# A change to a kernel

A Trainium2 kernel in raw Bass. Each change is traced through the code before it is run; then its result is given, and at the end why.

## The inputs

From the reference program:

~~~python
D_MODEL = 1024
BATCH = 1
SEQ = 256
DEPTH = 2
GRID_W = 64
CTX_LEN = 256
F_GROUPS = 4
F_GROUP_DIM = D_MODEL // 8
F_WIDTH = F_GROUPS * F_GROUP_DIM
HEAD_DIM = 64
N_HEADS = (D_MODEL // 2) // HEAD_DIM
N_KV_HEADS = N_HEADS // 4
GQ = N_HEADS // N_KV_HEADS
Q_WIDTH = N_HEADS * HEAD_DIM
KV_WIDTH = N_KV_HEADS * HEAD_DIM
KV_START = F_WIDTH + Q_WIDTH
MIX_IN = F_WIDTH + Q_WIDTH + 2 * KV_WIDTH
MIX_OUT = F_WIDTH + Q_WIDTH
Q_BLOCK = 128
ROPE_THETA = 10000.0
AXIS_ROT_DIM = HEAD_DIM // 2
ATTN_SCALE = HEAD_DIM ** -0.5
D_INNER = 2 * D_MODEL
SSM_HEAD_DIM = 64
N_SSM_HEADS = D_INNER // SSM_HEAD_DIM
N_GROUPS = 4
HEADS_PER_GROUP = N_SSM_HEADS // N_GROUPS
D_STATE = 128
D_CONV = 5
CONV_PAD = D_CONV // 2
CONV_DIM = D_INNER + 2 * N_GROUPS * D_STATE
SSM_IN = D_INNER + CONV_DIM + 2 * N_SSM_HEADS
CHUNK = 128
DT_MIN = 0.001
DT_MAX = 0.1
A_MIN = 1.0
A_MAX = 16.0
D_FF = 2816
N_EXPERTS = 8
TOP_K = 2
D_FF_EXPERT = 3584
N_EVEN = (DEPTH + 1) // 2
N_ODD = DEPTH // 2
~~~

The reference program's inputs, by name, type and shape:

~~~text
x: float32 [1, 256, 1024]
c: float32 [1, 1024]
ctx: float32 [1, 256, 1024]
c_ctx: float32 [1024]
ada_w: float32 [2, 1024, 6144]
ada_b: float32 [2, 6144]
norm_w: float32 [2, 4, 1024]
mix_in_w: float32 [1, 1024, 1280]
q_norm_w: float32 [1, 64]
k_norm_w: float32 [1, 64]
mix_out_w: float32 [1, 1024, 1024]
ffn_gu_w: float32 [1, 1024, 5632]
ffn_down_w: float32 [1, 2816, 1024]
ssm_in_w: float32 [1, 1024, 5184]
ssm_conv_w: float32 [1, 5, 3072]
ssm_conv_b: float32 [1, 3072]
ssm_dt_bias: float32 [1, 2, 32]
ssm_a_log: float32 [1, 2, 32]
ssm_d: float32 [1, 32]
ssm_norm_w: float32 [1, 2048]
ssm_out_w: float32 [1, 2048, 1024]
router_w: float32 [1, 1024, 8]
moe_gu_w: float32 [1, 8, 1024, 7168]
moe_down_w: float32 [1, 8, 3584, 1024]
~~~

## The kernel

This version passes the check below. Parts that the changes do not touch are left out, as marked.

~~~python
from contextlib import ExitStack
import numpy as np
import concourse.bass as bass
from concourse import mybir
P = 128
D_MODEL = 1024
SEQ = 256
CTX_LEN = 256
GRID_W = 64
F_GROUPS = 4
F_GROUP_DIM = D_MODEL // 8
F_WIDTH = F_GROUPS * F_GROUP_DIM
# ... lines 13 to 122 left out
LOAD_NO = {key: i for i, key in enumerate(LOADS)}
def place_loads():
    place, before, count, owner = [], [], [0] * KEPT_SLOTS, {}
# ... lines 126 to 176 left out
def build(nc, A, out):
    es = ExitStack()
    with es:
        def sb(name, shape, dt=F32):
            return es.enter_context(nc.sbuf_tensor(name, shape, dt))
        def sem(name):
            return es.enter_context(nc.semaphore(name))
        bank = [es.enter_context(nc.psum_tensor(f"bank{i}", [P, 512], F32)) for i in range(8)]
# ... lines 185 to 191 left out
        xres = sb("xres", [P, 2, D_MODEL])
# ... lines 193 to 200 left out
        rstd = sb("rstd", [P, 32])
# ... lines 202 to 310 left out
        yout = v3(o0.take(2 * D_MODEL), 2)
        mgrow = [o0.take(D_MODEL) for _ in range(2)][::-1]
        mptmp = o0.take(D_MODEL)
        mt32, mt32b = o0.take(D_MODEL), o0.take(D_MODEL)
# ... lines 315 to 323 left out
        xT = [v3(t, KC) for t in (mt32, hH)]
# ... lines 325 to 339 left out
        mask = v3(o0.take(16), 2)
        posm = v3(o0.take(16), 2)
        pos_r = v3(o0.take(16), 2)
        posm2 = v3(o0.take(16), 2)
        comb_r = v3(o0.take(16), 2)
        gd, ge, gs, g1, g2 = (o0.take(2) for _ in range(5))
        most_f = o0.take(1)
        cntf, key_, rank, idsf, cnt_r, adj = (o0.take(8) for _ in range(6))
        cmp_ = v3(o0.take(64), 8)
        one_r = v3(o0.take(64), 8)
        prod = v3(o0.take(64), 8)
        prod2 = o0.take(128).rearrange("p (b r n) -> p b r n", b=2, r=8)
        extra = [ar[:, AR - UNIT:], ar[:, 6 * D_MODEL:8 * D_MODEL], ar[:, 3 * D_MODEL:5 * D_MODEL],
                 ar[:, 8 * D_MODEL:10 * D_MODEL], ar[:, 10 * D_MODEL:12 * D_MODEL], ar[:, 0:2 * D_MODEL]]
        assert o0.at <= AR - UNIT, o0.at
        idx8 = sb("idx8", [P, 2, 8], U32)
        cnt = sb("cnt", [P, 9], I32)
        ids = sb("ids", [P, 8], I32)
        raw_landed = [sem(f"raw_landed{i}") for i in range(RAW)]
        extra_landed = [sem(f"extra_landed{i}") for i in range(KEPT_SLOTS - RAW)]
        once_landed = sem("once_landed")
        hi_ready, lo_ready, piece_used = sem("hi_ready"), sem("lo_ready"), sem("piece_used")
# ... lines 362 to 369 stand in the diff
        ld_x, ld_ctx, ld_con, ld_first, ld_vec, ld_qkw, ld_ssm, ld_rw = (
            sem(n) for n in ("ld_x", "ld_ctx", "ld_con", "ld_first", "ld_vec", "ld_qkw", "ld_ssm", "ld_rw"))
        zeroed, vec_t, vec_cols, sc_ready = (
            sem(n) for n in ("zeroed", "vec_t", "vec_cols", "sc_ready"))
        mod_ready = sem("mod_ready")
        n_rms, xn_ready, xt_done, xmod_done, xsplit_done = (
            sem(n) for n in ("n_rms", "xn_ready", "xt_done", "xmod_done", "xsplit_done"))
        lin_evac = sem("lin_evac")
        dft_t1, dft_t1s, dft_out, dft_hi, dft_lo = (sem(n) for n in ("dft_t1", "dft_t1s", "dft_out", "dft_hi", "dft_lo"))
        qk_ss, qk_rms, qk_ready, qk_t, qk_tc = (
            sem(n) for n in ("qk_ss", "qk_rms", "qk_ready", "qk_t", "qk_tc"))
        at_s, at_mx, at_exp, at_nrm, at_t, at_pt, at_pv, at_oh, at_ol = (
            sem(n) for n in ("at_s", "at_mx", "at_exp", "at_nrm", "at_t", "at_pt", "at_pv", "at_oh", "at_ol"))
        grow_t, grow_ready = sem("grow_t"), sem("grow_ready")
        po_ss, po_rms, po_rstd, po_t, po_done = (sem(n) for n in ("po_ss", "po_rms", "po_rstd", "po_t", "po_done"))
        sil_done, h_done, ht_t, ht_hi, ht_lo, y_evac = (
            sem(n) for n in ("sil_done", "h_done", "ht_t", "ht_hi", "ht_lo", "y_evac"))
        f_hi, f_lo = sem("f_hi"), sem("f_lo")
        g_hi, first_hi = sem("g_hi"), sem("first_hi")
        dt_rows, dt_cols = sem("dt_rows"), sem("dt_cols")
        dt_v, dt_e, dt_a, dt_t, dt_x = (sem(n) for n in ("dt_v", "dt_e", "dt_a", "dt_t", "dt_x"))
        pr_first = sem("pr_first")
        pr_copy, cv_v, cv_acc, cv_out, tr_t, tr_copy, cb_t, cb_m = (
            sem(n) for n in ("pr_copy", "cv_v", "cv_acc", "cv_out", "tr_t", "tr_copy", "cb_t", "cb_m"))
        zs_done = sem("zs_done")
        xe_ready, st_t, st_done = (sem(n) for n in ("xe_ready", "st_t", "st_done"))
        bc_t, ce_exp, sg_ready, mt_exp, mt_ready, ce_ready, yy_t = (
            sem(n) for n in ("bc_t", "ce_exp", "sg_ready", "mt_exp", "mt_ready", "ce_ready", "yy_t"))
        gy_v, gy_done, gq_done, gn_t, gn_copy, gn_rms, gf_v, gf_hi, gf_done = (
            sem(n) for n in ("gy_v", "gy_done", "gq_done", "gn_t", "gn_copy", "gn_rms", "gf_v", "gf_hi", "gf_done"))
        lg_t, rt_v, rt_e, rt_t, rt_done = (sem(n) for n in ("lg_t", "rt_v", "rt_e", "rt_t", "rt_done"))
        slot_ready, gat_t, gat_mod, gat_hi, gat_lo, gs_ready, gs_t, gT_ready, cmb_t, cmb_add = (
            sem(n) for n in ("slot_ready", "gat_t", "gat_mod", "gat_hi", "gat_lo", "gs_ready", "gs_t", "gT_ready", "cmb_t", "cmb_add"))
        rw_scaled, lg_const, rt_cnt = (sem(n) for n in ("rw_scaled", "lg_const", "rt_cnt"))
        so_half, o_sq, o_ev, x_half = (sem(n) for n in ("so_half", "o_sq", "o_ev", "x_half"))
        e_sq = sem("e_sq")
        rx_t, rx_act, rx_dve = (sem(n) for n in ("rx_t", "rx_act", "rx_dve"))
        stored, first_added = sem("stored"), sem("first_added")
        vstep, astep = sem("vstep"), sem("astep")
# ... lines 409 to 412 left out
            return 2 * a if a < ADA_FIRST else 2 * a + U_MIXIN + U_MIXIN % 2
        U_MOE = unit_of_split(S_MOE)
        def wcols(w, c0, n):
            return w.rearrange("(t p) n -> p t n", p=P)[:, :, c0:c0 + n]
        def slot(u):
            ffn_u, first_u, end_u = (unit_of_split(s) for s in (S_FFN, S_Z, S_SSMOUT))
            if u < ffn_u:
                return u % RAW
            if u < first_u:
                return (u - ffn_u) % FFN_SLOTS
            if u < end_u + RAW:
                return (u - first_u) % (RAW // 2)
            return (u - end_u - RAW // 2) % RAW
        def raw_ada(a):
            s = slot(unit_of_ada(a))
            return raw[:, s:s + 2, :].rearrange("p s n -> p (s n)").rearrange("p (t n) -> p t n", t=KC)
        def rawv(u, t):
            return raw[:, slot(u), :].rearrange("p (t n) -> p t n", t=t)
        order_moe = moe_order(MOE_STEPS)
        def pos_of(order):
            return {k: i for i, k in enumerate(order)}
# ... lines 434 to 439 stand in the diff
                 [(2, b // 2, b) for b in range(4)] + [(3, 0, b) for b in range(2)])
        N_MLP, N_SSM, N_MOE = 4, 8, 12
        POSTS = ([(0, b // 2, b) for b in range(4)] + [(1, b // 2, b) for b in range(4)] +
                 [(2, 0, b) for b in range(2)] + [(3, 0, b) for b in range(2)])
        GROWS = [(0, 0), (0, 1), (1, 0), (1, 1), (2, 0), (3, 0)]
        def grow_tile(r):
            return grow[r] if r < 4 else mgrow[r - 4]
        def grow_bank(r, k):
            return bank[4 + 2 * (r % 2) + k]
        def norms(n):
            return n + 2
        def norm_bank(n, k):
            if n == 2:
                return bank[6 + k // 4][:, (k % 4) * P:(k % 4 + 1) * P]
            return bank[(4 if 6 <= n < 10 else 0) + 2 * (n % 2) + k // 4][:, (k % 4) * P:(k % 4 + 1) * P]
        def grow_of(n):
            return GROWS.index(POSTS[n][:2])
        def post_src(n):
            b = POSTS[n][2]
            return y[:, b, :] if n < 8 else yout[:, b, :]
        def xn_of(n):
# ... lines 461 to 487 left out
        CONV_X, CONV_B, CONV_C = range(4), 4, 5
# ... lines 489 to 565 left out
        def _(sp):
# ... lines 567 to 574 left out
            def load(u, kind, n, dst, src):
                free(u)
                sp.dma_start(dst, src).then_inc(raw_landed[slot(u)], 16)
# ... lines 578 to 589 left out
            sp.dma_start(xres[:, :, :], A["x"].rearrange("o (b p) n -> p (o b) n", p=P)).then_inc(ld_x, 16)
# ... lines 591 to 635 left out
            for n, (kind, g, i) in enumerate(ssd_order):
# ... lines 637 to 643 left out
                if n == 2:
                    sp.wait_ge(xsplit_done, norms(N_SSM + 4))
                    for dst, src in ((dbias, A["ssm_dt_bias"].rearrange("l d h -> (l d h)")),
                                     (arow, A["ssm_a_log"].rearrange("l d h -> (l d h)")),
                                     (drow, A["ssm_d"][0])):
                        sp.dma_start(dst, src.partition_broadcast(P)).then_inc(ld_ssm, 16)
# ... lines 650 to 678 left out
            for i, (kind, n) in enumerate(LOADS):
                p, k, s, j = STREAM[n]
                if (kind, p) not in role:
                    if kind == "l" and p == 0:
                        sp.wait_ge(rank_done, 1)
# ... lines 684 to 721 left out
            sp.dma_start(rows[:, 0, :], xres[:, 0, :]).then_inc(stored, 16)
            for half in range(2):
                o = slice(half * 512, (half + 1) * 512)
                sp.wait_ge(po_done, 11 + half)
                sp.dma_start(rows[:, 1, o], xres[:, 1, o]).then_inc(stored, 16)
            sp.wait_ge(stored, 48)
        @block.gpsimd
        def _(pool):
# ... lines 730 to 797 left out
            pool.tensor_tensor(xres[:, 0, :], xres[:, 0, :], mptmp, ALU.add).then_inc(first_added, 1)
        @block.tensor
        def _(pe):
# ... lines 801 to 806 left out
            def fill(o, n):
                for _ in range(n):
                    mm(o, ident, con[:, 0:256], start=True, stop=True)
# ... lines 810 to 876 left out
            fill(bank[4][:, 0:256], 4)
# ... lines 878 to 882 left out
            fill(bank[4][:, 0:256], 2)
            ada_a(3)
            ada_b(3)
            fill(bank[4][:, 0:256], 7)
# ... lines 887 to 959 left out
            for j in range(N_PAIRS + 2):
                if j == 4:
                    fill(bank[4][:, 0:256], 6)
# ... lines 963 to 967 left out
                if j >= CTX_PAIR:
                    fill(bank[7][:, 256:512], 1 if j % 4 else 2 if j < N_PAIRS else 3)
# ... lines 970 to 977 left out
            fill(bank[7][:, 256:512], 6)
# ... lines 979 to 1004 left out
            for i in range(N_MIXOUT):
# ... lines 1006 to 1014 left out
                if i == 12:
                    pe.wait_ge(lin_evac, LIN_MIXOUT + 4)
                    fill(bank[0][:, 0:256], 4)
# ... lines 1018 to 1020 left out
            fill(bank[0][:, 0:256], 7)
# ... lines 1022 to 1053 left out
            fill(bank[4][:, 0:256], 3)
# ... lines 1055 to 1093 left out
            for blocks, n in ((LAT, 10), (CTX, 12)):
                if blocks is CTX:
                    fill(bank[5][:, 0:256], 5)
# ... lines 1097 to 1131 left out
            def to_tok(g, i):
# ... lines 1133 to 1141 left out
                for b in range(NBLK):
                    src = bT[:, b * P:(b + 1) * P] if i == CONV_B else \
                        xs[:, g % 2 if b in LAT else 2, i, (b % 2) * P:(b % 2 + 1) * P]
                    m = pe.transpose(bank[5 - i % 2][:, b * P:(b + 1) * P], src, ident)
# ... lines 1146 to 1189 left out
            def state_lat(g, d):
                if g == N_GROUPS - 1 and d == 0:
                    fill(bank[5][:, 256:512], 3)
# ... lines 1193 to 1214 left out
            def ssm_out(i, h, blocks=LAT):
# ... lines 1216 to 1219 left out
                for b in blocks:
                    for t in range(2):
                        k = 4 * kq + 2 * h + t
                        m = tok3(out_bank(b, half)[:, :], xh16[:, k, b * P:(b + 1) * P],
# ... lines 1224 to 1229 left out
            def project(g, k):
# ... lines 1231 to 1244 left out
                if k == 9 and g == 0:
                    fill(bank[2][:, 0:256], 3)
                if k >= 5:
                    to_tok(g, k - 5)
                if k == 9:
                    if g == 0:
                        fill(bank[2][:, 0:256], 3)
                    cb(g)
            def late_fill(g, n):
                pe.wait_ge(*((pr_copy, 12) if g == 0 else (gn_copy, N_GROUPS - 1)))
                fill(bank[0][:, 0:256] if g == 0 else bank[5][:, 256:512], n)
# ... lines 1256 to 1283 left out
            fill(bank[2][:, 0:256], 4)
# ... lines 1285 to 1302 left out
                for i in (6, 7):
                    for h in range(2):
                        ssm_out(i, h, (b,))
                if b == 0:
                    pe.wait_ge(ld_rw, 16)
                    pe.wait_ge(grow_ready, 6)
                    for k in range(KC):
                        m = mm(bank[7][:, 0:8], ada[:, 1, 24 + k, 0:1].to_broadcast((P, P)), rw[:, k, :],
                               start=(k == 0), stop=(k == KC - 1))
                    m.then_inc(lg_const, 1)
            def rows_t(b, half):
                pe.wait_ge(*((po_done, 9 + b) if half else (x_half, b + 1)))
                pe.wait_ge(grow_ready, 5 + b)
                for k in range(4 * half, 4 * half + 4):
                    m = pe.transpose(bank[4 + 2 * b + half][:, (k % 4) * P:(k % 4 + 1) * P],
                                     xres[:, b, k * P:(k + 1) * P], ident)
                m.then_inc(rx_t, 1)
            def logits(b):
                for k in range(KC):
                    if k % 4 == 0:
                        pe.wait_ge(*((rx_dve, 1) if b == 1 and k == 4 else (rx_act, 2 * b + k // 4 + 1)))
                    m = mm((bank[0], bank[4])[b][:, 0:8], xT[b][:, k, :], rwa[:, k, :], start=(k == 0), stop=(k == KC - 1))
# ... lines 1325 to 1339 stand in the diff
            mm(bank[1][:, 8:16], ones, mask[:, 0, :], start=False, stop=True).then_inc(rt_t, 1)
            mm(bank[3][:, 0:8], ones, mask[:, 0, :], start=True, stop=False)
            mm(bank[3][:, 0:8], ones, mask[:, 1, :], start=False, stop=True).then_inc(rt_cnt, 1)
            def mpiece(p, a):
                return hi[:, p % SPL, a:a + 512], lo[:, p % SPL, a:a + 512]
            def heavy_gu(n, p, k, s, i):
                x_hi, x_lo = xgh2[p % 2], xgl2[p % 2]
                if k == "g" and i == 0:
                    wait_from(pe, hh_done, n_th(p, s, 0))
                for t in range(2):
                    q = 2 * n + t
                    pe.wait_ge(m_lo, q + 1)
                    if s < LAST:
                        c = 2 * i + t
                        if k == "g" and s == 0 and c % 4 == 0:
                            pe.wait_ge(gat_lo, 2 * p + c // 4 + 1)
                        for half in range(2):
                            if k == "u" and c == 0:
                                pe.wait_ge(sh_done, n_th(p, s, half) + 1)
                            m = tok3(bank[4 + half][:, :], x_hi[:, c, :], x_lo[:, c, :], *mpiece(q, half * 512),
                                     first=(c == 0), last=(c == KC - 1))
                    else:
# ... lines 1362 to 1381 left out
            def light_unit(l):
# ... lines 1383 to 1385 left out
                if j == 0:
                    if k == "g":
                        wait_from(pe, hl_done, FSTEPS * p + s)
                        if s == 0:
                            pe.wait_ge(xl_ready, 2 * p + 1)
                    elif k == "u":
                        pe.wait_ge(sl_done, FSTEPS * p + s + 1)
                    else:
                        pe.wait_ge(tl_c, FSTEPS * p + s + 1)
                        if s == 0:
                            wait_from(pe, yl_evac, p)
# ... lines 1397 to 1415 left out
            def turn_heavy(p, s, half):
# ... lines 1417 to 1421 left out
                elif s == 1 and half == 0:
                    pe.wait_ge(*((xl_ready, 2 * p + 2) if p < HEAVY - 1 else (cmb_add, 4 * p - 2)))
                elif s == 2 and half == 0:
                    pe.wait_ge(*((xl_ready, 2 * p + 3) if p < HEAVY - 1 else (cmb_add, 4 * p)))
                for q in range(4):
                    a = half * 512 + q // 2 * 256
                    m = pe.transpose(bank[6][:, q * P:(q + 1) * P], hH[:, a + q % 2:a + 256:2], ident)
                m.then_inc(ht_t, 1)
            def turn_light(p, s):
                pe.wait_ge(hl_done, FSTEPS * p + s + 1)
                if s == 0:
                    pe.wait_ge(*((xl_ready, 1) if p == 0 else (cmb_add, 4 * p - 2)))
                elif s == 1:
                    pe.wait_ge(*((xl_ready, 2) if p == 0 else (cmb_add, 4 * p)))
                elif s == 2:
                    pe.wait_ge(gT_ready, p + 1)
                else:
                    pe.wait_ge(tl_c, FSTEPS * p + s)
                for q in range(fwide(s) // P):
                    a = q // 2 * 256
                    m = pe.transpose(bank[7][:, q * P:(q + 1) * P], hL[:, a + q % 2:a + 256:2], ident)
                m.then_inc(tl_t, 1)
            def gather_first():
# ... lines 1445 to 1452 stand in the diff
                pe.wait_ge(slot_ready, 2)
                pe.wait_ge(gat_mod, 2)
                for k in range(KC):
                    for b in range(2):
                        m = mm(bank[7][:, k * LIGHT_CAP:(k + 1) * LIGHT_CAP], xres[:, b, k * P:(k + 1) * P],
                               slot1[:, b, P:], start=(b == 0), stop=(b == 1))
                m.then_inc(gl_t, 1)
            def gather_pair(p, part):
                if part == 0:
                    pe.wait_ge(slot_ready, 2 * p + 2)
                pe.wait_ge(tl_c, FSTEPS * (p - 1) + 1 + part)
                if p == 1:
                    pe.wait_ge(ht_lo, 2 + 2 * part)
                else:
                    pe.wait_ge(cmb_add, 4 * (p - 1) - 2 + 2 * part)
                w = P + LIGHT_CAP
                for q in range(4):
                    k = 4 * part + q
                    for b in range(2):
                        m = mm(bank[6 + q // 2][:, (q % 2) * w:(q % 2 + 1) * w], xres[:, b, k * P:(k + 1) * P],
                               slot1[:, b, :], start=(b == 0), stop=(b == 1))
                m.then_inc(gat_t, 1)
            def turn_slots(p):
                pe.wait_ge(gs_ready, p + 1)
                pe.wait_ge(*((xl_ready, 2 * p + 3) if p < HEAVY - 1 else (tl_c, FSTEPS * p + 2)))
# ... lines 1478 to 1485 left out
            def combine_light(p, b, o):
                pe.wait_ge(yl_evac, p + 1)
# ... lines 1488 to 1490 left out
            def combine(p, b):
                if b == 0:
                    pe.wait_ge(ht_lo, n_th(p + 1, 0, 1) + 1)
                    pe.wait_ge(tl_c, FSTEPS * (p + 1))
                else:
                    pe.wait_ge(ht_lo, n_th(p + 1, 1, 1) + 1)
                    pe.wait_ge(*((xl_ready, 2 * p + 4) if p + 1 < HEAVY - 1 else (tl_c, FSTEPS * (p + 1) + 1)))
# ... lines 1498 to 1522 left out
            for role, n in WORK:
# ... lines 1524 to 1533 left out
                if n == NSTREAM - 2:
# ... lines 1535 to 1537 left out
                    pe.wait_ge(tl_c, FSTEPS * HEAVY)
# ... lines 1539 to 1585 left out
            def gather_rest(e):
                pe.wait_ge(slot_ready, S_MOE2 + e + 1)
                pe.wait_ge(cmb_add, A_MOE + 4 * e)
                for k in range(KC):
                    for b in range(2):
                        m = mm(bank[2 + k // 4][:, (k % 4) * P:(k % 4 + 1) * P], xres[:, b, k * P:(k + 1) * P],
                               slot1[:, b, 0:P], start=(b == 0), stop=(b == 1))
                    if k % 4 == 3:
                        m.then_inc(gat_t, 1)
# ... lines 1595 to 1614 left out
            with pe.If(most > CAP):
                with pe.Fori(0, N_EXPERTS) as e:
# ... lines 1617 to 1622 left out
                    with pe.Else():
                        for s, before, per in ((m_used, MAIN_PIECES + e * MOE_PIECES, MOE_PIECES),
                                               (ht_t, T_MOE + e * MOE_STEPS, MOE_STEPS),
                                               (gat_t, G_MOE + 2 * e, 2), (gs_t, HEAVY + e, 1), (cmb_t, A_MOE + 4 * e, 4)):
# ... lines 1627 to 1629 left out
        def _(act):
# ... lines 1631 to 1653 left out
            def hi_main(q):
                if q >= MAIN_PIECES:
                    return
                i = LOAD_NO[("h", q // 2)]
                if q % 2 == 0:
                    act.wait_ge(m_landed(i), landed_main(i))
                if q < SPL:
                    act.wait_ge(piece_used, P_MOE - SPL + q + 1)
                else:
                    act.wait_ge(m_used, q - SPL + 1)
                A_(hi[:, q % SPL, :], m_raw(i)[:, (q % 2) * PIECE:(q % 2 + 1) * PIECE], ACT.Copy).then_inc(m_hi, 1)
# ... lines 1665 to 1671 left out
            def own(ins):
                ins.then_inc(astep, 1)
                steps[0] += 1
                act.wait_ge(astep, steps[0])
# ... lines 1676 to 1885 left out
            def conv_in(g, i):
# ... lines 1887 to 1899 left out
                src = bank[i % 2][:, 0:ns * SEQ]
                A_(cacc[n % 2][:, 0:ns * SEQ], src, ACT.Identity, scale=cols[:, a:a + 1],
                   bias=cols[:, V_CONVB + ch:V_CONVB + ch + 1])
                A_(cpad[n % 2][:, 0:ns, 2:2 + SEQ], v3(src, ns), ACT.Copy).then_inc(pr_copy, 1)
            def conv_out(g, i):
# ... lines 1905 to 1908 left out
                src = cacc[n % 2] if i != CONV_C else cacc[n % 2][:, 0:SEQ]
                if i < 4:
                    src = v3(src, 2)
                dst = bT if i == CONV_B else cT[g % 2] if i == CONV_C else xs[:, g % 2::2 - g % 2, i, :]
                A_(dst, src, ACT.Silu).then_inc(cv_out, 1)
# ... lines 1914 to 2036 left out
            def out_square(b, half):
                if b == 0:
                    act.wait_ge(so_half, half + 1)
                else:
                    act.wait_ge(piece_used, P_MOE - 2 * (1 - half))
                c = 26 + 2 * b + half
                A_(sgH[:, half * 512:(half + 1) * 512], out_bank(b, half)[:, :], ACT.Square,
                   accum_out=ss[:, c:c + 1]).then_inc(o_sq, 1)
            def out_rms(n):
                act.wait_ge(po_ss, n + 1)
                A_(rms[:, 14 + n:15 + n], ss[:, 14 + n:15 + n], ACT.Sqrt, scale=1.0 / D_MODEL, bias=epsc[:, 0:1]
                   ).then_inc(po_rms, 1)
            def row_rms(b):
                n = N_MOE + b
                act.wait_ge(po_done, n - 3)
                own(A_(sgH, xres[:, b, :], ACT.Square, accum_out=ss[:, n:n + 1]))
                A_(rms[:, n:n + 1], ss[:, n:n + 1], ACT.Sqrt, scale=1.0 / D_MODEL, bias=epsc[:, 0:1]).then_inc(n_rms, 1)
            def rows_copy(b, half):
                act.wait_ge(rx_t, 2 * b + half + 1)
                A_(xT[b][:, 4 * half:4 * half + 4, :], v3(bank[4 + 2 * b + half][:, :], 4), ACT.Copy).then_inc(rx_act, 1)
            out_square(0, 0)
            out_square(0, 1)
            out_rms(8)
            hi_main(0)
# ... lines 2061 to 2072 stand in the diff
            A_(ge, gd, ACT.Exp).then_inc(rt_e, 1)
            a3, b3 = mod_cols(3, 0)
            def modulated(dst, src, k):
# ... lines 2076 to 2084 stand in the diff
                act.wait_ge(gl_t, 1)
                for k in range(KC):
                    i = modulated(xL[0][:, k, :], bank[7][:, k * LIGHT_CAP:(k + 1) * LIGHT_CAP], k)
                i.then_inc(xl_ready, 1)
            def mod_pair(p, part):
                w = P + LIGHT_CAP
                act.wait_ge(gat_t, 2 * p + part + 1)
                act.wait_ge(gat_lo, 2 * p)
                for q in range(4):
                    k = 4 * part + q
                    i = modulated(mt32[:, k * P:(k + 1) * P], bank[6 + q // 2][:, (q % 2) * w:(q % 2) * w + P], k)
                i.then_inc(gat_mod, 1)
                for q in range(4):
                    k = 4 * part + q
                    i = modulated(xL[p % 2][:, k, :], bank[6 + q // 2][:, (q % 2) * w + P:(q % 2 + 1) * w], k)
                i.then_inc(xl_ready, 1)
            def silu_heavy(n, p, s):
                act.wait_ge(m_used, 2 * n + 2)
                wait_from(act, hh_done, n_th(p, s, 0))
                for half in range(halves(s)):
                    A_(sgH[:, half * 512:(half + 1) * 512], bank[4 + half][:, :], ACT.Silu).then_inc(sh_done, 1)
# ... lines 2106 to 2120 left out
            def turned_light(p, s):
                act.wait_ge(tl_t, FSTEPS * p + s + 1)
# ... lines 2123 to 2125 left out
                A_(hTL[:, 0:n, :], v3(bank[7][:, 0:n * P], n), ACT.Copy).then_inc(tl_c, 1)
# ... lines 2127 to 2130 left out
            def y_light(l, p):
                act.wait_ge(l_used, l + 1)
                wait_from(act, cmb_t, 4 * p)
                A_(yL, bank[2][:, :], ACT.Copy).then_inc(yl_evac, 1)
# ... lines 2135 to 2159 left out
            for role, n in WORK:
# ... lines 2161 to 2164 left out
                hi_main(2 * n + SPL)
                hi_main(2 * n + SPL + 1)
# ... lines 2167 to 2171 left out
            def gather_mod(e):
                a_, b_ = mod_cols(3, 0)
                for k in range(KC):
                    if k % 4 == 0:
                        act.wait_ge(gat_t, G_MOE + 2 * e + k // 4 + 1)
                    i = A_(mt32[:, k * P:(k + 1) * P], bank[2 + k // 4][:, (k % 4) * P:(k % 4 + 1) * P],
# ... lines 2178 to 2211 left out
            def end_square(i, count):
                b, half = divmod(i, 2)
                act.wait_ge(cmb_add, count)
                A_((mt32, mt32b)[b][:, half * 512:(half + 1) * 512], yout[:, b, half * 512:(half + 1) * 512], ACT.Square,
# ... lines 2216 to 2244 left out
        def _(dve):
            TT, TS, STT = dve.tensor_tensor, dve.tensor_scalar, dve.scalar_tensor_tensor
# ... lines 2247 to 2260 left out
            def lo_main(q):
                if q < MAIN_PIECES:
                    dve.wait_ge(m_hi, q + 1)
                    src = m_raw(LOAD_NO[("h", q // 2)])
                    TT(lo[:, q % SPL, :], src[:, (q % 2) * PIECE:(q % 2 + 1) * PIECE], hi[:, q % SPL, :].bitcast(F32),
                       ALU.subtract).then_inc(m_lo, 1)
# ... lines 2267 to 2270 left out
            def own(ins):
                ins.then_inc(vstep, 1)
                steps[0] += 1
                dve.wait_ge(vstep, steps[0])
# ... lines 2275 to 2286 left out
            def scale_cols(m):
                l, w = divmod(m, 2)
                STT(moda[:, m, :, :], ada[:, l, 24 * w + KC:24 * w + 2 * KC, :], 1.0, norm_w(l, 2 * w),
                    ALU.add, ALU.mult).then_inc(mod_ready, 1)
            def scale_half(h):
                k = slice(4 * h, 4 * h + 4)
                STT(moda[:, 0, k, :], ada[:, 0, KC + 4 * h:KC + 4 * h + 4, :], 1.0, norm_w(0, 0)[:, k, :],
# ... lines 2294 to 2298 left out
            def norm_a(n):
                dve.wait_ge(n_rms, n + 1)
                own(dve.reciprocal(rstd[:, n:n + 1], rms[:, n:n + 1]))
                TS(xn_of(n), xblk[NORMS[n][2]], rstd[:, n:n + 1], None, ALU.mult).then_inc(xn_ready, 1)
            def norm_b(n):
                b = NORMS[n][2]
                dve.wait_ge(xmod_done, norms(n + 1))
                own(dve.tensor_copy(xh[:, :, b * P:(b + 1) * P], v3(t32_of(n), KC)))
                TT(xl[:, :, b * P:(b + 1) * P], v3(t32_of(n), KC), xh[:, :, b * P:(b + 1) * P].bitcast(F32), ALU.subtract
                   ).then_inc(xsplit_done, 1)
            def norm_b_half(n, h):
                k, o = slice(4 * h, 4 * h + 4), slice(n * P, (n + 1) * P)
                t = v3(t32_of(n), KC)[:, k, :]
                dve.wait_ge(xmod_done, 2 * h + n + 1)
                own(dve.tensor_copy(xh[:, k, o], t))
                TT(xl[:, k, o], t, xh[:, k, o].bitcast(F32), ALU.subtract).then_inc(xsplit_done, 1)
            def post(n):
                m, s, b = POSTS[n]
                t = ptmp if n < 8 else mptmp
                dve.wait_ge(po_rms, n + 1)
                dve.reciprocal(rstd[:, 14 + n:15 + n], rms[:, 14 + n:15 + n]).then_inc(po_rstd, 1)
                dve.wait_ge(po_rstd, n + 1)
                dve.wait_ge(grow_ready, grow_of(n) + 1)
                STT(t, post_src(n), rstd[:, 14 + n:15 + n], grow_tile(grow_of(n)), ALU.mult, ALU.mult
                    ).then_inc(po_t, 1)
# ... lines 2324 to 2343 stand in the diff
            norm_a(1)
            for h in range(2):
                for a in ((1, 2), (3,))[h]:
                    ada_take(a)
                dve.wait_ge(ada_done, 3 + h)
                scale_half(h)
                for n in range(2):
                    if h == 1:
                        lo_to(n + 1)
                    norm_b_half(n, h)
            norm_a(2)
            norm_a(3)
            lo_to(SPL)
            for n in range(2, 4):
                norm_b(n)
            for u in range(U_MIXIN):
                lo_to(min(2 * u + 2 + SPL, 2 * S_MIXOUT))
            dve.wait_ge(lin_evac, LIN_MIXOUT)
            dve.wait_ge(ld_qkw, 32)
            dve.wait_ge(ld_first, 16)
            def heads(b, n0=0, n1=10):
                a = F_WIDTH
# ... lines 2366 to 2464 left out
            def ada_rows(j, h):
# ... lines 2466 to 2469 left out
                for k in range(4 * h, 4 * h + 4):
                    for s in sum_sides(a):
                        w, c_ = wsum[h][:, k - 4 * h, :], sc[:, k, s:s + 1]
                        i = TS(asum[s], w, c_, None, ALU.mult) if k == 0 else STT(asum[s], w, c_, asum[s], ALU.mult, ALU.add)
# ... lines 2474 to 2546 left out
            STT(st2, st1, -1.0, st1, ALU.mult, ALU.max).then_inc(dt_v, 1)
# ... lines 2548 to 2557 left out
            for k in range(7, 0, -1):
                own(STT(p_, p_, 1.0 / (2 * k + 1), st3, ALU.add, ALU.mult))
            own(STT(p_, p_, 1.0, st2, ALU.add, ALU.mult))
            own(TS(st1, st1, 0.0, None, ALU.max))
            d_ = dt_[:, :, :].rearrange("p b n -> p (b n)")
            own(STT(d_, p_, 2.0, st1, ALU.mult, ALU.add))
            STT(dta[:, :, :], dt_[:, :, :], 1.0, arow.unsqueeze(1).to_broadcast((P, NBLK, 64)), ALU.mult, ALU.mult
                ).then_inc(dt_a, 1)
            TT(selr, ident[:, 0:64], ident[:, 64:128], ALU.add).then_inc(dt_x, 1)
            def conv(g, i):
# ... lines 2568 to 2576 left out
                for j, t in enumerate(side):
# ... lines 2578 to 2580 left out
                    STT(o, x, w, o, ALU.mult, ALU.add).then_inc(cv_v if t < D_CONV - 1 else cv_acc, 1)
            def norm_ab(g):
                dve.wait_ge(gn_rms, g + 1)
                own(dve.reciprocal(ssg[g], ssg[g]))
                for k in range(4 * g, 4 * g + 4):
                    STT(gy[:, k, :], gy[:, k, :], cols[:, V_SNORM + k:V_SNORM + k + 1], ssg[g], ALU.mult, ALU.mult
# ... lines 2587 to 2633 left out
            def gated(g):
                dve.wait_ge(yy_t, (g + 1) * NQ)
                dve.wait_ge(cv_out, 6 * (g + 1))
                for c in range(4):
                    x = xs[:, g % 2, c, :]
                    STT(x, x, dcol[:, 4 * g + c:4 * g + c + 1], bank[6 + c // 2][:, (c % 2) * SEQ:(c % 2 + 1) * SEQ],
# ... lines 2640 to 2667 left out
                    TT(aT[64:128, :], bank[3][64:128, 0:256], aT[64:128, :].bitcast(F32), ALU.subtract).then_inc(dt_x, 1)
                    dve.wait_ge(dt_e, 5)
                    own(TT(eE[:, :, :], eE[:, :, :], dt_[:, :, :], ALU.mult))
                    TT(eE[:, 2, 0:32], eE[:, 2, 0:32], cdec[:, 3, 0:32], ALU.mult)
                    TT(eE[:, 3, 32:64], eE[:, 3, 32:64], cdec[:, 2, 32:64], ALU.mult).then_inc(dt_x, 1)
                    dve.wait_ge(dt_e, 6)
                    own(TT(own_bias, own_bias, acum[:, 0:2, :], ALU.add))
            for g in range(N_GROUPS):
                for k in range(SLOTS):
                    scan(g, k)
            lo_to(2 * S_SSMOUT + 3 + SPL)
            gated(N_GROUPS - 1)
            lo_to(2 * S_SSMOUT + 4 + SPL)
            norm_ab(2)
            norm_lo(2)
            lo_to(2 * S_SSMOUT + 7 + SPL)
            norm_ab(3)
            lo_to(2 * S_SSMOUT + 9 + SPL)
            norm_lo(3)
            lo_to(P_MOE)
            dve.wait_ge(ld_rw, 16)
            TT(rwa[:, :, :], rw[:, :, :], moda[:, 3, :, 0:1].to_broadcast((P, KC, 8)), ALU.mult).then_inc(rw_scaled, 1)
# ... lines 2690 to 2696 stand in the diff
            for b in range(2):
                n = N_MOE + b
                dve.wait_ge(n_rms, n + 1)
                own(dve.reciprocal(rstd[:, n:n + 1], rms[:, n:n + 1]))
                dve.wait_ge(lg_t, b + 1)
                own(STT(lg[:, b, :], (bank[0], bank[4])[b][:, 0:8], rstd[:, n:n + 1], lgc, ALU.mult, ALU.add))
                own(dve.max(top[:, b, :], lg[:, b, :]))
                own(dve.max_index(idx8[:, b, :], top[:, b, :], lg[:, b, :]))
            own(dve.tensor_copy(idxf[:, :, :], idx8[:, :, :]))
            own(TT(sel12, iota8.unsqueeze(1).unsqueeze(1).to_broadcast((P, 2, 2, 8)),
                   idxf[:, :, 0:2].unsqueeze(3).to_broadcast((P, 2, 2, 8)), ALU.is_equal))
            TT(mask[:, :, :], sel1, sel2, ALU.add).then_inc(rt_v, 1)
            TT(gd, top[:, :, 1], top[:, :, 0], ALU.subtract).then_inc(rt_v, 1)
            dve.wait_ge(rt_v, 1)
            own(TS(posm[:, :, :], mask[:, :, :], -1000.0, 1000.0, ALU.mult, ALU.add))
            dve.wait_ge(rt_t, 1)
            own(TT(posm[:, :, :], v3(bank[1][:, 0:16], 2), posm[:, :, :], ALU.add))
            def slots(pos, r):
                for b in range(2):
                    i = TS(slot1[:, b, 0:P], iota, pos[:, b, bass.ds(r, 1)], rstd[:, N_MOE + b:N_MOE + b + 1],
                           ALU.is_equal, ALU.mult)
                i.then_inc(slot_ready, 1)
            def slots_light(p):
                for b in range(2):
                    i = TS(slot1[:, b, P:], iota[:, 0:LIGHT_CAP], pos_r[:, b, HEAVY + p:HEAVY + p + 1],
                           rstd[:, N_MOE + b:N_MOE + b + 1], ALU.is_equal, ALU.mult)
# ... lines 2723 to 2732 left out
            def gather_split(p, parts=(0, 1)):
                for half in parts:
                    x, k = v3(mt32, KC), slice(4 * half, 4 * half + 4)
                    dve.wait_ge(gat_mod, 2 * p + half + 1)
                    dve.tensor_copy(xgh2[p % 2][:, k, :], x[:, k, :]).then_inc(gat_hi, 1)
                    dve.wait_ge(gat_hi, 2 * p + half + 1)
                    TT(xgl2[p % 2][:, k, :], x[:, k, :], xgh2[p % 2][:, k, :].bitcast(F32), ALU.subtract).then_inc(gat_lo, 1)
# ... lines 2740 to 2753 left out
            def mul_light(l, p, s):
                n = fwide(s)
                dve.wait_ge(l_used, l + 1)
                wait_from(dve, tl_t, FSTEPS * p + s)
                dve.wait_ge(sl_done, FSTEPS * p + s + 1)
                TT(hL[:, 0:n], sgL[:, 0:n], bank[3][:, 0:n], ALU.mult).then_inc(hl_done, 1)
            def add_half(p, b, half, src):
                dve.wait_ge(cmb_t, 4 * p + 2 * b + half + 1)
                o = yout[:, b, half * 512:(half + 1) * 512]
                if p == 0:
                    dve.tensor_copy(o, src[:, :]).then_inc(cmb_add, 1)
                else:
                    dve.wait_ge(cmb_add, 4 * (p - 1) + 2 * b + half + 1)
                    TT(o, o, src[:, :], ALU.add).then_inc(cmb_add, 1)
# ... lines 2768 to 2770 left out
                if (k, s, i) in (("g", 1, 1), ("g", 1, 2)):
                    turned_heavy(p, 0, i - 1)
                if (k, s, i) in (("g", 2, 1), ("g", 2, 2)):
                    turned_heavy(p, 1, i - 1)
                if (k, s) == ("g", LAST):
                    turned_heavy(p, 2, i)
                if (k, s, i) == ("d", 2, 1):
                    turned_heavy(p, LAST, 0)
                if (k, s, i) == ("d", LAST, 1):
                    y_heavy(n, p)
            def after_split(p, k, s, i):
                if (k, s, i) == ("g", 1, 0) and p < HEAVY - 1:
                    dve.wait_ge(gat_t, 2 * p + 2)
                    dve.wait_ge(gl_t, 1)
                    slots(pos_r, p + 1)
                    slots_light(p + 1)
                if (k, s, i) == ("g", 2, 0):
                    gates(p)
                if k == "u" and s in (1, 2) and i == 0 and p > 0:
                    for half in range(2):
                        add_half(p - 1, s - 1, half, bank[6 + half])
# ... lines 2792 to 2798 stand in the diff
            own(TS(key_[:, 0:1], key_[:, 0:1], 100000.0, None, ALU.add))
            own(TT(cmp_[:, :, :], key_.unsqueeze(1).to_broadcast((P, 8, 8)), key_.unsqueeze(2).to_broadcast((P, 8, 8)),
                   ALU.is_gt))
            own(dve.tensor_reduce(rank, cmp_[:, :, :], AX.X, ALU.add))
            own(TT(one_r[:, :, :], rank.unsqueeze(1).to_broadcast((P, 8, 8)), iota8.unsqueeze(2).to_broadcast((P, 8, 8)),
                   ALU.is_equal))
            own(TT(prod[:, :, :], one_r[:, :, :], iota8.unsqueeze(1).to_broadcast((P, 8, 8)), ALU.mult))
            own(dve.tensor_reduce(idsf, prod[:, :, :], AX.X, ALU.add))
# ... lines 2807 to 2813 stand in the diff
            def gate_rows():
                dve.wait_ge(rt_e, 1)
                own(TS(adj, iota8, float(HEAVY), float(CAP - LIGHT_CAP), ALU.is_ge, ALU.mult))
                own(TS(gs, ge, 1.0, None, ALU.add))
                own(dve.reciprocal(g1, gs))
                own(TT(g2, ge, g1, ALU.mult))
                for b in range(2):
                    own(TS(comb[:, b, :], sel1[:, b, :], g1[:, b:b + 1], None, ALU.mult))
                    own(STT(comb[:, b, :], sel2[:, b, :], g2[:, b:b + 1], comb[:, b, :], ALU.mult, ALU.add))
                own(TT(prod2, one_r.unsqueeze(1).to_broadcast((P, 2, 8, 8)), comb.unsqueeze(2).to_broadcast((P, 2, 8, 8)), ALU.mult))
                own(dve.tensor_reduce(comb_r[:, :, :], prod2, AX.X, ALU.add))
                own(TT(posm2[:, :, :], pos_r[:, :, :], adj.unsqueeze(1).to_broadcast((P, 2, 8)), ALU.add))
                own(TS(posm2[:, :, :], posm2[:, :, :], -float(CAP), None, ALU.add))
                own(TT(prod[:, :, :], one_r[:, :, :], cntf.unsqueeze(1).to_broadcast((P, 8, 8)), ALU.mult))
                own(dve.tensor_reduce(cnt_r, prod[:, :, :], AX.X, ALU.add))
                own(TT(cnt_r, cnt_r, adj, ALU.add))
                own(dve.tensor_reduce(most_f, cnt_r, AX.X, ALU.max))
                dve.tensor_copy(cnt[:, 8:9], most_f)
                dve.tensor_copy(cnt[:, 0:8], cnt_r).then_inc(rt_done, 1)
            for role, n in WORK:
                p, k, s, i = STREAM[n]
# ... lines 2835 to 2839 left out
                lo_main(2 * n + SPL)
                lo_main(2 * n + SPL + 1)
# ... lines 2842 to 2846 left out
            def gather_split_rest(e):
                for half in range(2):
                    x, k = v3(mt32, KC), slice(4 * half, 4 * half + 4)
# ... lines 2850 to 2853 left out
            def add_rest(e, b):
                for half in range(2):
# ... lines 2856 to 2858 left out
                    o = yout[:, b, half * 512:(half + 1) * 512]
# ... lines 2860 to 2893 left out
            def end_scaled(b):
                n = 10 + b
                dve.wait_ge(po_rms, n + 1)
                dve.reciprocal(rstd[:, 14 + n:15 + n], rms[:, 14 + n:15 + n]).then_inc(po_rstd, 1)
                dve.wait_ge(po_rstd, n + 1)
                dve.wait_ge(grow_ready, grow_of(n) + 1)
                STT((mptmp, mpjunk)[b], yout[:, b, :], rstd[:, 14 + n:15 + n], mgrow[1], ALU.mult, ALU.mult).then_inc(po_t, 1)
            def end_rest():
# ... lines 2902 to 2905 left out
                for half in range(2):
                    o = slice(half * 512, (half + 1) * 512)
                    TT(xres[:, 1, o], xres[:, 1, o], mpjunk[:, o], ALU.add).then_inc(po_done, 1)
# ... lines 2909 to 2960 left out
~~~

## The check

Each version is built for the chip and then run in the instruction-level simulator with its race detector on. The run must end, and the outputs must be finite and agree with the reference within bounds. A version can fail by a data race, a semaphore race, a deadlock, NaN or inf, wrong values, a read of memory that it has not written, or a refusal by the build. The simulator fills memory that was never written with NaN and refuses most reads of bytes that still belong to an earlier tile.

## Change 1, to the kernel above

~~~diff
--- before.py
+++ after.py
@@ -362,8 +362,8 @@
         m_hi, m_lo, m_used = sem("m_hi"), sem("m_lo"), sem("m_used")
         l_used, sh_done, hh_done, sl_done, hl_done = (
             sem(n) for n in ("l_used", "sh_done", "hh_done", "sl_done", "hl_done"))
-        tl_t, tl_c, yl_evac, gl_t, xl_ready, rank_done = (
-            sem(n) for n in ("tl_t", "tl_c", "yl_evac", "gl_t", "xl_ready", "rank_done"))
+        tl_t, tl_c, yl_evac, gl_t, xl_ready, rank_done, gat_pair = (
+            sem(n) for n in ("tl_t", "tl_c", "yl_evac", "gl_t", "xl_ready", "rank_done", "gat_pair"))
         ada_used, ada_part, ada_col, ada_done = (sem(n) for n in ("ada_used", "ada_part", "ada_col", "ada_done"))
         wsum_landed = [sem(f"wsum_landed{i}") for i in range(2)]
         wsum_used = sem("wsum_used")
@@ -434,6 +434,7 @@
         pos_moe = pos_of(order_moe)
         xblk = [xres[:, 0, :], xres[:, 1, :], xctx[:, 0, :], xctx[:, 1, :]]
         SSM_OUT = ((0, 0), (1, 0), (0, 1), (1, 1), (2, 0), (2, 1), (3, 0), (3, 1))
+        first_banks = (6, 0, 7, 2)
         def out_bank(b, half):
             return bank[2 * half + b]
         NORMS = ([(0, b // 2, b) for b in range(4)] + [(1, b // 2, b) for b in range(4)] +
@@ -1325,15 +1326,13 @@
                 m.then_inc(lg_t, 1)
             rows_t(0, 0)
             rows_t(0, 1)
-            fill(bank[7][:, 256:512], 7)
-            rows_t(1, 0)
+            fill(bank[7][:, 256:512], 3)
             pe.wait_ge(rw_scaled, 1)
             logits(0)
+            rows_t(1, 0)
             rows_t(1, 1)
-            pe.wait_ge(o_ev, 4)
-            fill(bank[2][:, 0:256], 2)
             logits(1)
-            fill(bank[2][:, 0:256], 4)
+            fill(bank[2][:, 0:256], 3)
             pe.wait_ge(rt_v, 1)
             mm(bank[1][:, 0:8], strict, mask[:, 0, :], start=True, stop=True)
             mm(bank[1][:, 8:16], strict, mask[:, 1, :], start=True, stop=False)
@@ -1445,8 +1444,10 @@
                 pe.wait_ge(slot_ready, 1)
                 for k in range(KC):
                     for b in range(2):
-                        m = mm(bank[6 + k // 4][:, (k % 4) * P:(k % 4 + 1) * P], xres[:, b, k * P:(k + 1) * P],
+                        m = mm(bank[first_banks[k // 2]][:, k % 2 * P:(k % 2 + 1) * P], xres[:, b, k * P:(k + 1) * P],
                                slot1[:, b, 0:P], start=(b == 0), stop=(b == 1))
+                    if k % 4 == 1:
+                        m.then_inc(gat_pair, 1)
                     if k % 4 == 3:
                         m.then_inc(gat_t, 1)
             def gather_first_light():
@@ -2061,12 +2062,12 @@
             out_square(1, 0)
             out_square(1, 1)
             out_rms(9)
-            row_rms(0)
             rows_copy(0, 0)
             rows_copy(0, 1)
-            hi_main(1)
+            row_rms(0)
             rows_copy(1, 0)
             row_rms(1)
+            hi_main(1)
             hi_main(2)
             hi_main(3)
             act.wait_ge(rt_v, 2)
@@ -2076,9 +2077,9 @@
                 return A_(dst, src, ACT.Identity, scale=a3[:, k:k + 1], bias=b3[:, k:k + 1])
             def mod_first():
                 for k in range(KC):
-                    if k % 4 == 0:
-                        act.wait_ge(gat_t, k // 4 + 1)
-                    i = modulated(mt32[:, k * P:(k + 1) * P], bank[6 + k // 4][:, (k % 4) * P:(k % 4 + 1) * P], k)
+                    if k % 2 == 0:
+                        act.wait_ge(gat_pair if k % 4 == 0 else gat_t, k // 4 + 1)
+                    i = modulated(mt32[:, k * P:(k + 1) * P], bank[first_banks[k // 2]][:, k % 2 * P:(k % 2 + 1) * P], k)
                     if k % 4 == 3:
                         i.then_inc(gat_mod, 1)
             def mod_first_light():
@@ -2324,20 +2325,22 @@
                 dve.wait_ge(po_t, n + 1 if n < 8 else n - 1)
                 TT(xblk[b], xblk[b], t, ALU.add).then_inc(po_done, 1)
             def post_out(b):
-                n = 8 + b
-                for half in range(2):
-                    dve.wait_ge(o_sq, 2 * b + half + 1)
-                    dve.tensor_copy(yout[:, b, half * 512:(half + 1) * 512], out_bank(b, half)[:, :]).then_inc(o_ev, 1)
-                c = 26 + 2 * b
+                n, c = 8 + b, 26 + 2 * b
+                if b == 0:
+                    for half in range(2):
+                        dve.wait_ge(o_sq, half + 1)
+                        dve.tensor_copy(yout[:, 0, half * 512:(half + 1) * 512], out_bank(0, half)[:, :]).then_inc(o_ev, 1)
+                dve.wait_ge(o_sq, 2 * b + 2)
                 TT(ss[:, 14 + n:15 + n], ss[:, c:c + 1], ss[:, c + 1:c + 2], ALU.add).then_inc(po_ss, 1)
                 dve.wait_ge(po_rms, n + 1)
                 dve.reciprocal(rstd[:, 14 + n:15 + n], rms[:, 14 + n:15 + n]).then_inc(po_rstd, 1)
                 dve.wait_ge(po_rstd, n + 1)
-                dve.wait_ge(o_ev, 2 * b + 2)
+                dve.wait_ge(o_ev, 2)
                 dve.wait_ge(grow_ready, 5)
                 for half in range(2):
                     o = slice(half * 512, (half + 1) * 512)
-                    own(STT(mptmp[:, o], yout[:, b, o], rstd[:, 14 + n:15 + n], mgrow[0][:, o], ALU.mult, ALU.mult))
+                    src = yout[:, 0, o] if b == 0 else out_bank(1, half)[:, :]
+                    own(STT(mptmp[:, o], src, rstd[:, 14 + n:15 + n], mgrow[0][:, o], ALU.mult, ALU.mult))
                     TT(xres[:, b, o], xres[:, b, o], mptmp[:, o], ALU.add).then_inc(po_done if half else x_half, 1)
             ada_take(0)
             norm_a(0)
@@ -2690,7 +2693,6 @@
             dve.wait_ge(lg_const, 1)
             own(dve.tensor_copy(lgc, bank[7][:, 0:8]))
             post_out(0)
-            lo_main(0)
             post_out(1)
             dve.wait_ge(rx_t, 4)
             dve.tensor_copy(xT[1][:, 4:8, :], v3(bank[7][:, :], 4)).then_inc(rx_dve, 1)
@@ -2792,7 +2794,7 @@
                 if k == "d" and s in (0, 1) and i == 1 and p < HEAVY - 1:
                     gather_split(p + 1, (s,))
             slots(posm, 0)
-            lo_main(1)
+            lo_main(0)
             dve.wait_ge(rt_cnt, 1)
             own(dve.tensor_copy(cntf, bank[3][:, 0:8]))
             own(STT(key_, cntf, 8.0, iota8, ALU.mult, ALU.subtract))
@@ -2807,7 +2809,9 @@
             dve.tensor_copy(ids[:, :], idsf).then_inc(rank_done, 1)
             own(TT(prod2, one_r.unsqueeze(1).to_broadcast((P, 2, 8, 8)), posm.unsqueeze(2).to_broadcast((P, 2, 8, 8)), ALU.mult))
             own(dve.tensor_reduce(pos_r[:, :, :], prod2, AX.X, ALU.add))
-            gather_split(0)
+            gather_split(0, (0,))
+            lo_main(1)
+            gather_split(0, (1,))
             lo_main(2)
             slots_light(0)
             lo_main(3)
~~~

### Trace

1. Hunks in diff order.
 - (a) Adds semaphore `gat_pair`.
 - (b) Adds `first_banks = (6, 0, 7, 2)`.
 - (c) PE: first fill (bank 7) cut from 7 to 3; `logits(0)` now precedes `rows_t(1, 0)`; `wait_ge(o_ev, 4)` and a bank 2 fill removed; the last bank 2 fill goes from 4 to 3.
 - (d) `gather_first` spreads k over banks 6, 0, 7, 2 and increments `gat_pair`.
 - (e) ACT: `rows_copy(0, *)` goes before `row_rms(0)`; `hi_main(1)` goes after `row_rms(1)`.
 - (f) `mod_first` reads the new banks with new waits.
 - (g) `post_out`: b = 1 reads PSUM directly, with no copy to `yout`.
 - (h) DVE: `lo_main(0)` leaves the place between the two `post_out` calls and replaces `lo_main(1)` after `slots(posm, 0)`; `lo_main(1)` goes between the halves of `gather_split(0)`.

2. The printed semaphore names plus the small arrays come to fewer than the 256 on the core, of which some are reserved. One more likely fits.

3. (d) and (f), counts. PE: k=1 gives `gat_pair` 1, k=3 `gat_t` 1, k=5 `gat_pair` 2, k=7 `gat_t` 2. ACT: k=0 waits `gat_pair` 1, k=2 waits `gat_t` 1, k=4 waits `gat_pair` 2 (4//4+1), k=6 waits `gat_t` 2. Every wait names the increment of the pair it reads. Banks: k 0,1 in 6; 2,3 in 0; 4,5 in 7; 6,7 in 2, each at columns 0:256 on both engines. While ACT reads one bank, PE writes another, so the same-bank collision that the PSUM page warns of does not arise. The total of `gat_t` stays 2, so `mod_pair` for p=1 still waits for 3 and 4.

4. Accumulation in these banks: each k runs b=0 with start and b=1 with stop before the next start. No open group has its bits cleared.

5. Do banks 0 and 2 still have readers when `gather_first` writes? Bank 0 holds `logits(0)`, read by an `own(STT(lg...))`. PE waits `slot_ready` 1, incremented later in the DVE's order than that completed read. Bank 2 holds `out_bank(0, 1)`, read by ACT's square (before `o_sq` 2) and by DVE's copy. DVE waits `o_sq` 2 and `o_ev` 2 before the `x_half` increment that `rows_t(0, 0)` needs. Both reads are finished. Bank 6 was read by `rows_copy(1, 0)`, and `logits(1)` waits `rx_act` 3. Bank 7 was read by DVE, and `logits(1)` waits `rx_dve` 1.

6. Who writes banks 0 and 2 after the gather, while `mod_first` may still read them? `gather_first_light` targets bank 7 and waits `gat_mod` 2. The first light unit waits `xl_ready` 1, which ACT increments in `mod_first_light`; the modulate that carries it also waits for `gl_t` 1, which follows `gat_mod` 2 on PE. Heavy units write banks 4 and 5; at c=4 they wait `gat_lo` 2, which needs `gat_mod` 2. Any later down product sits behind that on PE. The heavy down banks and the WORK setup (1498-1533) are left out. No printed fill follows `gather_first`'s call point.

7. (c) and (e), cycle hunt. PE: `rows_t(0,0)` needs `x_half` 1, `rows_t(0,1)` needs `po_done` 9; both come from `post_out(0)`. `logits(0)` needs `rw_scaled` 1, before `post_out(0)` on DVE, and `rx_act` 1 and 2. ACT reaches `rows_copy(0,0)` after `out_rms(9)`, which needs `po_ss` 10 from `post_out(1)`. That needs `o_sq` 4, and ACT issues those squares before `out_rms(9)`. The links that return to PE, such as `piece_used`, are already passed. Then `rows_t(1,0)` needs `x_half` 2 and `rows_t(1,1)` needs `po_done` 10, both from `post_out(1)`, which needs only `po_rms` 10. DVE's `rx_t` 4 follows. `row_rms(0)` waits po_done 9, `row_rms(1)` waits 10. The chain has a valid order throughout.

8. Semaphore value check for `rows_copy`: `rx_t` is incremented in PE order (0,0), (0,1), (1,0), (1,1), unchanged by moving `logits(0)` among them. ACT still produces `rx_act` 1, 2, 3 in the order that `logits` expects.

9. Removed `o_ev` 4 wait: what did it protect? It covered DVE copies from banks 1 and 3 and the fill of bank 2. The fill is covered in step 5. `logits(1)` writes bank 4, whose reader `rows_copy(0,0)` is behind `rx_act` 1. Banks 1 and 3 are now read by the `own(STT(...))` of `post_out(1)`. PE's next writes there, `mm(bank[1][:, 0:8], strict...)` and `mm(bank[3]...)`, come after `rt_v` 1, which DVE increments far later. ACT's squares are carried by `o_sq` 4 into DVE and on into `rt_v`. Does any other wait want `o_ev` 3 or 4? None is printed; parts of the SP queue are left out.

10. Fill of bank 7, columns 256:512: DVE's `lgc` copy is complete before `post_out(0)`. The row banks of r=5 were read before `grow_ready` 6, which PE awaited ahead of `lg_const`.

11. (g) operands. STT takes `out_bank(1, half)` in PSUM, `rstd` and `mgrow[0]` in SBUF: one tensor input from PSUM, which is allowed. Output is SBUF fp32, widths 512. For b=1, `o_sq` 4 implies the squares of banks 1 and 3 have completed, so the sums are final and columns 28 and 29 of `ss` are written. The square for half 1 waited `piece_used` P_MOE. For b=0 the copies still feed `yout[:, 0, o]` under `o_ev` 2.

12. Is `yout[:, 1, :]` read before a write now? `add_half` with p == 0 copies into it, and `end_scaled` and `end_square` read it only after the additions. `post_out(1)` names the bank instead. `mptmp` reuse: a reciprocal and a `po_rstd` 10 wait separate the last TT of `post_out(0)` from the next STT on the in-order DVE.

13. (h) `m_hi` and `m_lo` still rise in order 0, 1, 2, 3. `lo_main(0)` needs `m_hi` 1, from `hi_main(0)` ahead of everything. `lo_main(1)` needs `m_hi` 2, from `hi_main(1)`, whose load is the one piece 0 used; it now follows `rank_done`, so `rank_done` cannot be held up by it. ACT's `hi_main(2)` sits before `rt_v` 2 as it did, while DVE's route to `rank_done` needs no `m_hi` above 1. The lo slot is free because hi waited `piece_used`.

14. `gather_split(0, (0,))` then `(1,)`: waits `gat_mod` 1, `gat_hi` 1, then 2, 2, with `lo_main(1)` writing only `lo`. ACT's `mod_first` does not depend on `lo_main`. In heavy unit 0 PE waits `m_lo` 1 and 2 with `gat_lo` 1; nothing feeds back to DVE.

15. `xT[0]` is `mt32`: `mod_first` overwrites it only after `gat_pair` 1, by when PE has completed `logits(0)`. `row_rms` writes only `sgH`, and its move past `rows_copy(0, *)` swaps no shared bytes in the printed lines.

16. Weighing: no fault found. The riskiest new access is the gather through banks 0 and 2, closed before by `slot_ready` 1 and after by `xl_ready` 1 and `gat_lo` 2. The residual risk is an unseen user of `o_ev` or of those banks. The forecast is a pass.

Verdict before the run: it passes the check (chance of passing: 88 in 100).

### Result

The version passed the check.

## Why change 1 passed

A near version failed with a data race:

~~~text
PsumBankConflict: PSUM bank conflict (core 0): Activation READ(bank6) and the earlier PE WRITE(bank6) both use PSUM bank 6, partitions 0-31, and nothing orders them: the earlier instruction is PE instruction #5088 and engine Activation is only synchronized with PE instructions through #5084.
Prior Instruction I-8837 :  PE Matmult out=[dt.float32@bank6_set+384:[[512, 128], [1, 128]]] in=[dt.float32@ar_set+15552:[[18600, 128], [1, 128]], dt.float32@xres_set+1408:[[2048, 128], [1, 128]]] start_tensor_calc=False stop_tensor_calc=True tile_size=(128, 128) tile_position=(0, 0)  update:S[gat_t]++1
[cut]
~~~

From that version to this one:

~~~diff
--- before.py
+++ after.py
@@ -435,4 +435,5 @@
         xblk = [xres[:, 0, :], xres[:, 1, :], xctx[:, 0, :], xctx[:, 1, :]]
         SSM_OUT = ((0, 0), (1, 0), (0, 1), (1, 1), (2, 0), (2, 1), (3, 0), (3, 1))
+        first_banks = (6, 0, 7, 2)
         def out_bank(b, half):
             return bank[2 * half + b]
@@ -1444,5 +1445,5 @@
                 for k in range(KC):
                     for b in range(2):
-                        m = mm(bank[6 + k // 4][:, (k % 4) * P:(k % 4 + 1) * P], xres[:, b, k * P:(k + 1) * P],
+                        m = mm(bank[first_banks[k // 2]][:, k % 2 * P:(k % 2 + 1) * P], xres[:, b, k * P:(k + 1) * P],
                                slot1[:, b, 0:P], start=(b == 0), stop=(b == 1))
                     if k % 4 == 1:
@@ -2079,5 +2080,5 @@
                     if k % 2 == 0:
                         act.wait_ge(gat_pair if k % 4 == 0 else gat_t, k // 4 + 1)
-                    i = modulated(mt32[:, k * P:(k + 1) * P], bank[6 + k // 4][:, (k % 4) * P:(k % 4 + 1) * P], k)
+                    i = modulated(mt32[:, k * P:(k + 1) * P], bank[first_banks[k // 2]][:, k % 2 * P:(k % 2 + 1) * P], k)
                     if k % 4 == 3:
                         i.then_inc(gat_mod, 1)
~~~

The change lets Activation start on the first gathered pair after `gat_pair` 1, while PE is still writing the next pair. That holds only if neighbouring pairs lie in different PSUM banks. `first_banks = (6, 0, 7, 2)`, indexed by `k // 2` in both `gather_first` and `mod_first`, puts k 0,1 in bank 6, k 2,3 in bank 0, k 4,5 in bank 7 and k 6,7 in bank 2.

The near version had the same `gat_pair` waits but used `bank[6 + k // 4]`, so k 0 to 3 shared bank 6. Its message names the PE write at bank 6 offset 384, with `update:S[gat_t]++1`. That is k=3, b=1, PE #5088. Activation was synchronized only through #5084. With two matmuls per k, four instructions earlier is k=1, b=1, the one that increments `gat_pair`. The Activation read is likely the k=0 modulate. Its columns differ from 384 onward, but the bank is the same.

The rule comes from the message and from the Trainium skill's PSUM page: two engines must be ordered by bank and quadrant, not by address. In the kernel before the change, the `gat_t` wait covered all four k of a bank.

The reused banks 0 and 2 had been read before `slot_ready` 1. Their later writers stand partly in left-out lines.

The trace in hindsight. Step 3 decided it: it matched each wait to its pair and found Activation and PE in different banks. The near version's message confirms that hazard. One side claim is false. Step 15 says "`row_rms` writes only `sgH`"; it also writes `ss[:, n:n+1]` through `accum_out` and `rms[:, n:n+1]`, columns 12 and 13. The move stays harmless, since `rows_copy` touches neither. Two phrases are also too strong. Step 7 says `post_out(1)` "needs only `po_rms` 10", but the code also waits `o_sq` 4, `po_rstd` 10, `o_ev` 2 and `grow_ready` 5. Step 13 puts `hi_main(0)` "ahead of everything", but the squares for b = 0 and `out_rms(8)` come before it on ACT. Neither closes a cycle in the printed lines. Step 6 rested partly on left-out lines for later writers of banks 0 and 2, and step 9 for other users of `o_ev`. The pass settles both doubts for the paths that this run executed in the simulator; it settles nothing about the chip.

To carry over. When a wait is split so that a consumer starts on part of a matmul group's output, check that the producer's next writes go to a different PSUM bank, not merely to other columns. Then check the earlier readers and later writers of each newly borrowed bank.
